# A change to a kernel

A Trainium2 kernel in raw Bass. Each change is traced through the code before it is run; then its result is given, and at the end why.

## The inputs

From the reference program:

~~~python
D_MODEL = 1024
BATCH = 1
SEQ = 256
DEPTH = 2
DA_HEADS = 4
DA_HEAD_DIM = 64
DA_WIDTH = DA_HEADS * 2 * DA_HEAD_DIM
CONV_CH = 512
CONV_WIDTH = 31
SB_HEADS = 8
SB_HEAD_DIM = 64
SB_WIDTH = SB_HEADS * SB_HEAD_DIM
N_BRANCH = 3
Q_BLOCK = 128
ROPE_THETA = 10000.0
MAX_POS_OFFSET = 1024
EPS = 1e-6
NEG_INF = -1e30
IN_SIZES = (DA_WIDTH, DA_WIDTH, DA_WIDTH, 2 * CONV_CH, SB_WIDTH, SB_WIDTH, SB_WIDTH, N_BRANCH * D_MODEL)
IN_COLS = sum(IN_SIZES)
IN_SPLITS = tuple(int(v) for v in np.cumsum(IN_SIZES)[:-1])
N_EXPERTS = 64
TOP_K = 8
N_GROUPS = 8
TOPK_GROUPS = 4
EXPERT_FF = 256
SHARED_FF = 256
ROUTED_SCALE = 2.5
EXPERT_BLOCK = 128
CTX_LEN = 256
GRID_W = 64
N_EVEN = (DEPTH + 1) // 2
N_ODD = DEPTH // 2
M_HEADS = 4
M_HEAD_DIM = D_MODEL // M_HEADS
M_WIDTH = M_HEADS * M_HEAD_DIM
M_CHUNK = 128
M_CONV = 3
P_WINDOWS = (2, 4, 8, 16)
P_GROUPS = len(P_WINDOWS)
P_GROUP_DIM = D_MODEL // P_GROUPS
P_WIDTH = P_GROUPS * P_GROUP_DIM
AB_WIDTH = M_WIDTH + P_WIDTH
def setup_inputs(seed=0):
    out = dict(first_inputs(seed))
    for name, value in second_inputs(seed + 1).items():
        if name != "x":
            out[name + "_2"] = value
    return out
def setup_inputs(seed=0):
    import zlib
    import numpy as np
    out = dict(_drawn_inputs(seed))
    spreads = {}
    factors = {'norm_mix_g': 4.078,
     'qn_g': 5.141,
     'kn_g': 6.735,
     'lam_q1': 4.167,
     'lam_k1': 6.063,
     'subln_g': 4.576,
     'b_dw': 5.315,
     'conv_ln_g': 6.273,
     'conv_ln_b': 8.0,
     'b_proj_b': 5.381,
     'g_pre_2': 3.778,
     'g_post_2': 7.163,
     'ab_mnorm_2': 22.421,
     'ab_pool_scale_2': 8.0,
     'c_sink_2': 64.0,
     'lam_q2': 2.858}
    for name, (base, spread) in spreads.items():
        noise = np.random.default_rng([zlib.crc32(name.encode()), seed]).standard_normal(out[name].shape)
        drawn = base * np.exp(spread * noise) if base else spread * noise
        out[name] = __import__('jax').numpy.asarray(drawn.astype(out[name].dtype))
    for name, factor in factors.items():
        out[name] = (out[name] * factor).astype(out[name].dtype)
    return out
~~~

## The kernel

This version passes the check below. Parts that the changes do not touch are left out, as marked.

~~~python
import itertools
import math
from contextlib import ExitStack
import numpy as np
import concourse.bass as bass
from concourse import mybir
F32 = mybir.dt.float32
F32R = mybir.dt.float32r
I32 = mybir.dt.int32
U32 = mybir.dt.uint32
ALU = mybir.AluOpType
ACT = mybir.ActivationFunctionType
AX = mybir.AxisListType.X
P = 128
D = 1024
# ... lines 16 to 20 left out
EXPERTS = 64
# ... lines 22 to 47 left out
def passes():
# ... lines 49 to 56 left out
    assert sorted(r for of in out for r, _ in of) == list(range(EXPERTS))
# ... lines 58 to 61 left out
def make_consts():
# ... lines 63 to 90 left out
    before = np.where(p[:, None] < p[None, :], 0.0, NEG)
# ... lines 92 to 97 left out
    e = np.arange(EXPERTS)
    ahead = np.where(e < FIXED, 65536 * (FIXED - e), 0) + 63 - e
    add("ahead_row", np.broadcast_to(ahead[None, :], (P, EXPERTS)))
    add("ahead", np.concatenate([ahead, np.zeros(P - EXPERTS)])[:, None])
    add("row", p[:, None])
    add("spare", np.array([SLOTS - room_for(r) for r in range(EXPERTS)] + [0] * (P - EXPERTS))[:, None])
# ... lines 104 to 137 left out
    def also(self, *key):
        assert key not in self.table, key
        self.table[key] = (self.sem, self.n)
    def all(self):
        return self.sem, self.n
class Kit:
    def __init__(self, nc, ctx, I, consts, out):
        self.nc, self.ctx, self.I, self.consts, self.out = nc, ctx, I, consts, out
        self.te, self.ac, self.ve, self.gp, self.sp = nc.tensor, nc.scalar, nc.vector, nc.gpsimd, nc.sync
        self.ev, self.ps = {}, {}
        self.pe = Signal(self.sem("matmul_done"), "pe", self.ev, self.ps)
        self.act = Signal(self.sem("act_done"), "act", self.ev, self.ps)
# ... lines 150 to 161 left out
        self.items, self.flat, self.after = [], {}, {}
# ... lines 163 to 168 left out
    def bank(self, *until, only=None):
        if only is None:
            only = self.rot[self.turn % len(self.rot)]
            self.turn += 1
        for key in self.until[only]:
            sem, value = yield key
            if self.te_seen.get(sem.name, 0) < value:
                self.te.wait_ge(sem, value)
                self.te_seen[sem.name] = value
        self.until[only] = until
        return self.banks[only]
# ... lines 180 to 185 left out
        if self.over or (self.need is not None and self.need not in K.ev):
# ... lines 187 to 193 left out
def run(K, programs, lasting=()):
# ... lines 195 to 215 left out
def meet(K, eng, own, name, wait=True):
# ... lines 217 to 222 left out
def products(te, o, pairs, first=True, last=True, lax=False):
    for i, (l, r) in enumerate(pairs):
        ins = te.matmul(o, l, r, start=(first and i == 0), stop=(last and i == len(pairs) - 1), skip_group_check=lax)
    return ins
class Arena:
    def __init__(self, K, at=0):
        self.K, self.at = K, at
# ... lines 230 to 239 left out
def memory(K):
    nc, ctx = K.nc, K.ctx
    late = CONST_COLS["band"][0]
    K.cst = K.sb("cst", [P, late + 2048])
    K.cst_place = K.cst[:, late:late + 2048]
    K.ring_t = K.sb("ring", [P, UNITS * UNIT])
    K.x_halves = K.sb("xT", [P, 2, 8, 256])
    K.xT = K.x_halves[:, 1]
    K.hT_at = nc.sbuf_base
    K.hT = K.sb("hT", [P, 4096])
    K.par = K.sb("par", [P, 938])
    K.by_rank = [K.sb("by_rank", [P, EXPERTS])[:, :].bitcast(I32)] * LAYERS
    K.ar_at = nc.sbuf_base
    K.ar = K.sb("ar", [P, AR_COLS])
    K.banks = [ctx.enter_context(nc.psum_tensor(f"ps{i}", [P, 512], F32)) for i in range(8)]
    K.wdw = [K.sb(f"wdw{l}", [P, 124]) for l in range(LAYERS)]
    K.pmisc = K.sb("pmisc", [P, P])
    K.turns = K.sb("turns", [P, 512])
    K.cosT, K.sinT = K.turns[:, 0:256], K.turns[:, 256:512]
    K.turns_kept = nc.dram_tensor("turns_kept", (P, 512), F32).ap()
    K.hc_kept = nc.dram_tensor("hc_kept", (P, 2048), F32).ap()
    K.ctx_parts = nc.dram_tensor("ctx_parts", (P, 512 * len(FILL)), F32).ap()
    K.landed = [K.sem(f"ring_landed{i}") for i in range(2 * UNITS)]
    K.direct_kept = nc.dram_tensor("direct_kept", (8, D), F32).ap()
    K.s_direct, K.n_direct = [K.sem(f"direct_row_kept{n}") for n in range(3)], [0] * 3
    K.s_direct_col, K.n_direct_col = K.sem("direct_cols"), 0
    K.mod_kept = [nc.dram_tensor(f"mod_kept{i}", (8, D), F32).ap() for i in range(4)]
    K.s_more = [[K.sem(f"more_landed{l}{i}") for i in range(2)] for l in range(LAYERS)]
    K.more = [[Signal(K.sem(f"more_{n}{l}"), n, K.ev, K.ps) for n in ("pe", "act", "dve")] for l in range(LAYERS)]
    K.h = K.hT[:, 0:2048].rearrange("p (k t) -> p k t", k=8)
    K.merged = K.hT[:, 2048:4096].rearrange("p (k t) -> p k t", k=8)
    K.ident, K.ones = C(K, "ident"), C(K, "ones")
# ... lines 272 to 277 left out
    K.craw = col(24).rearrange("p (c k) -> p c k", c=3)
    K.cact = col(24).rearrange("p (c k) -> p c k", c=3)
    K.bmod = [col(48).rearrange("p (j k) -> p j k", j=6) for _ in range(LAYERS)]
    K.bmod2 = [col(24).rearrange("p (j k) -> p j k", j=3) for _ in range(2)]
    K.gmix, K.gffn, K.gpre, K.gpost = [[col(8) for _ in range(2)] for _ in range(4)]
    K.brow = [col(64) for _ in range(LAYERS)]
    K.bgate, K.sink = col(4), col(16)
    K.mods = [col(48).rearrange("p (c j k) -> p c j k", c=1, j=6) for _ in range(LAYERS)]
    K.mods2 = [col(48).rearrange("p (c j k) -> p c j k", c=2, j=3) for _ in range(2)]
    K.neglam, K.sublnS = [[col(1) for _ in range(LAYERS)] for _ in range(2)]
    K.lams, K.lexp = col(4), col(4)
    K.amix, K.affn = [[col(8) for _ in range(LAYERS)] for _ in range(2)]
    K.sc2, K.gt2 = [[col(16).rearrange("p (s k) -> p s k", s=2) for _ in range(2)] for _ in range(2)]
    K.e_x, K.t_x = [[col(MORE)] * LAYERS for _ in range(2)]
    K.e_int = [col(1).bitcast(I32) for _ in range(LAYERS)]
    K.n_int = [col(1).bitcast(I32) for _ in range(LAYERS)]
    K.ctx_st = col(4)
# ... lines 295 to 297 left out
def k_major(flat, n, k=8):
    return flat[:, 0:k * n].rearrange("p (k n) -> p k n", k=k)
# ... lines 300 to 304 left out
def in_turn(l):
    out = []
    for p, of in enumerate(PASS):
# ... lines 308 to 311 left out
        out += [(p + 0.7, p + 1, "w2", r) for r, _ in of]
# ... lines 313 to 328 left out
def ring_plan(K):
    I = K.I
    def cols(key, w, c0, n, units):
        src = w.rearrange("(p k) n -> p k n", k=8)[:, :, c0:c0 + n]
        K.plan(key, units, [(lambda f: k_major(f, n), src)])
    def gate(l, b, after=((), ())):
        for q in range(2):
            cols(("in", l, 4 + b, q), I["w_in"][l], (4 + b) * D + q * 512, 512, 2)
            direct(l, after[q])
    def direct(l, ns):
        for _, j_l, j, q in direct_items(l, ns):
            cols(("mod", j_l, j, q), I["w_mod"][j_l], j * D + q * 512, 512, 2)
    def half(key, w, q):
        src = w.rearrange("(k p) n -> p k n", k=8)[:, 4 * q:4 * q + 4, :]
        K.plan(key, 2, [(lambda f: k_major(f, D, 4), src)])
    def rows(key, w, k, units):
        src = w.rearrange("(c p) n -> p c n", c=k)
        K.plan(key, units, [(lambda f: k_major(f, src.shape[2], k), src)])
    def shared(l):
        K.plan(("up", l, EXPERTS), 2, [(lambda f: f[:, 0:UNIT], I["ws1"][l].rearrange("(p k) f -> p (k f)", k=8)),
                                       (lambda f: f[:, UNIT:2 * UNIT], I["ws3"][l].rearrange("(p k) f -> p (k f)", k=8))])
        K.plan(("down", l, EXPERTS), 1, [(lambda f: k_major(f, D, 2), I["ws2"][l].rearrange("(j p) n -> p j n", j=2))])
    def experts(l):
# ... lines 352 to 355 left out
        consts = [("used", kind, 0, r)] if l else [("ctx_turned", 3)]
        for _, _, name, r in in_turn(l):
            (kind, u), last = where[name, r]
            if name == "fill":
                n, g = FILL[r]
                src = abw.rearrange("(p k) n -> p k n", k=8)[:, :, FILL_COL[n] * D + g * 256:FILL_COL[n] * D + g * 256 + 256]
                part = (lambda f: k_major(f, 256)), src
            else:
                part = (lambda f: f[:, 0:UNIT]), (name, 2 if name == "w2" else 8)
            if kind == "ring":
                place = kind, u
            else:
                place = K.cst_place if kind == "consts" else K.wbuf[u // 2][:, u % 2, :]
                place = place, [("used", last[0], l, last[1])] if last else wide[u // 2] if kind == "wide" else consts
            K.plan((name, l, r), 1, [part], place)
    def ctx_parts(key, first, n):
        K.after[key] = [("ctx_parts_kept",)]
        K.plan(key, 1, [(lambda f: f[:, 0:n * 512], K.ctx_parts[:, first * 512:(first + n) * 512])])
    abw = I["ab_w_in_2"][0]
    def mod(name, l, j):
        for q in range(2):
            cols((name, l, j, q), I["w_mod" if name == "mod" else "w_mod_2"][l], j * D + q * 512, 512, 2)
    for j in (1, 0):
        mod("mod", 0, j)
    for l in range(LAYERS):
        for key in early_at(l, "norm"):
            mod(*key)
        for b, after in ((1, ("va", "ua")), (2, ("ug", "qc")), (0, (None, "qk")), (3, (None, "vc"))):
            for q in range(2):
                cols(("in", l, b, q), I["w_in"][l], b * D + q * 512, 512, 2)
# ... lines 386 to 400 left out
        cols(("router", l), I["w_router"][l], 0, EXPERTS, 1)
# ... lines 402 to 406 left out
    cols(("gates",), abw, 7 * D, 16, 1)
    for g in range(4):
        if g > 0:
            ctx_parts(("ctx_pool", g), FILL.index(("pin", g)), 2)
        cols(("pin", g), abw, 5 * D + g * 256, 256, 1)
        cols(("pgate", g), abw, 6 * D + g * 256, 256, 1)
        if g == 1:
            rows(("poolw",), I["ab_pool_w_2"][0].rearrange("g c d -> (g c) d"), 8, 1)
    for h in range(4):
        for n, b in (("q", 0), ("k", 1), ("v", 2), ("o", 3), ("z", 4)):
            if n in ("q", "v"):
                ctx_parts(("ctx_qk" if n == "q" else "ctx_head", h), FILL.index((n, h)), 2 if n == "q" else 3)
            cols((n, h), abw, b * D + h * 256, 256, 1)
    for j in (1, 0):
        rows(("about", j), I["ab_w_out_2"][0, j * D:(j + 1) * D, :], 8, 4)
# ... lines 422 to 424 left out
    cols(("ckv",), cw, D, 512, 2)
    cols(("cz",), cw, D + 512, D, 4)
    rows(("cout",), I["c_w_out_2"][0], 8, 4)
    pos, live = 0, []
    K.loads = []
    def ring(key, pos, units, parts):
# ... lines 431 to 433 left out
        K.flat[key] = K.ring_t[:, pos * UNIT:(pos + units) * UNIT]
        K.loads.append((key, [("used", *x[2]) for x in under] + K.after.get(key, []), [(dst(K.flat[key]), src) for dst, src in parts]))
        return pos + units
    for key, units, parts, place in K.items:
        if place is None:
            pos = ring(key, pos if pos + units <= UNITS else 0, units, parts)
        elif not isinstance(place[0], str):
            K.flat[key] = place[0]
# ... lines 442 to 448 left out
def sp_program(K):
# ... lines 450 to 455 left out
    for n, (key, under, parts) in enumerate(K.loads):
        if key[0] in ("w1", "w3", "w2") and key[2] >= FIXED and key[1:] not in expert:
            sp.wait_ge(*(yield ("ranked", key[1])))
            expert[key[1:]] = sp.value_load(K.by_rank[key[1]][0:1, key[2]:key[2] + 1], min_val=0, max_val=EXPERTS - 1)
# ... lines 460 to 462 left out
        for dst, src in parts:
            if key[0] in ("w1", "w3", "w2"):
# ... lines 465 to 476 left out
    K.rows, K.lamrow, K.posi = arena(3, P), arena(8, 64), arena(256)
    K.posf, K.ang, K.rn, K.wrap = [arena(256) for _ in range(4)]
    K.rt0 = arena(2, 1024)
    K.xin = K.hT[:, 0:2048].rearrange("p (i d) -> p i d", i=2)
    I = K.I
    K.misc, at = [], 0
    K.misc_rows = []
# ... lines 484 to 501 left out
    K.n_rows = at
    K.PM = {k: K.pmisc[:, o:o + n] for k, o, n in K.misc}
def act_params(K):
    ac, I = K.ac, K.I
# ... lines 506 to 510 left out
    I = K.I
    K.gp.wait_ge(*(yield ("ring", "mod", 0, 0, 1)))
    def load(dst, src, slow=False):
        K.gp.dma_start(dst, src, allow_slow_non_contiguous=slow).then_inc(K.s_par, 16)
# ... lines 515 to 538 left out
def late_consts(K):
    late = CONST_COLS["band"][0]
    K.gp.wait_ge(*(yield ("used", *K.where[1]["consts"][:1], 1, K.where[1]["consts"][1])))
# ... lines 542 to 545 left out
def pe_mod_rows(K, name, l, j, col, only=None, busy=0):
    te = K.te
    for q in range(2):
        w = k_major(K.flat[name, l, j, q], 512)
# ... lines 550 to 558 left out
        K.pe.also("used", name, l, j, q)
# ... lines 560 to 563 left out
    te = K.te
# ... lines 565 to 643 left out
def direct_weights(K, item):
    return k_major(K.flat[item], 512)
# ... lines 646 to 659 left out
def pe_direct(K, l, ns, only=None):
    te = K.te
    for item in direct_items(l, ns):
# ... lines 663 to 668 left out
        K.pe.also("used", *item)
# ... lines 670 to 718 left out
def act_ctx_sums(K):
# ... lines 720 to 725 left out
    ac.activation(st[:, 2:4], st[:, 0:2], ACT.Ln, bias=C(K, "eps"), scale=1.0 / D).then_inc(*K.act())
# ... lines 727 to 759 left out
    te = K.te
# ... lines 761 to 789 left out
    te = K.te
# ... lines 791 to 853 left out
def act_norm_sum(K, tag, c0, n, sq, r, before, table=True):
# ... lines 855 to 863 left out
    ac.activation(r, K.ps["norm_sum", tag][:, 0:n], ACT.Ln, bias=C(K, "eps"), scale=1.0 / D).then_inc(*K.act())
# ... lines 865 to 873 left out
def act_norm(K, tag, c0, n, h, shift, sq, r, before, table=True):
# ... lines 875 to 881 left out
        ins = K.te.matmul(b[:, 0:n], K.ones, sq[:, k, :], start=(k == 0), stop=(k == 7))
# ... lines 883 to 896 left out
    K.sq8, K.r1 = arena(8, 256), arena(256)
    arena = Arena(K)
    K.qR, K.kR = arena(4, 256), arena(4, 256)
    K.va, K.vc = arena(2, 512), arena(2, 512)
    K.hpad, K.acc = arena(4, 286), arena(4, 256)
    K.qc, K.kc = K.merged[:, 0:4, :], K.merged[:, 4:8, :]
    keep = arena.at
    K.q_raw, K.q_sq, K.q_t1, K.q_r = [[arena(2, 256) for _ in range(2)] for _ in range(4)]
    arena = Arena(K, keep)
    K.oa, K.oc = arena(4, 256), arena(4, 256)
    K.diff = [dict(s=arena(2, 256), a=arena(256), st=arena(8), at=arena(3, P), o=arena(256)) for _ in range(2)]
    K.stick_z, K.stick_e = [[arena(384) for _ in range(2)] for _ in range(2)]
    K.lnm, K.lnr = arena(256), arena(256)
    K.gate_b = arena(8, 256)
    both = K.gate_b.rearrange("p k t -> p (k t)")
    K.rt1 = [both[:, n * 1024:(n + 1) * 1024] for n in range(2)]
    K.mcol = [arena(8, 8) for _ in range(6)]
    K.cact2 = arena(8, 32)
    K.direct_rows = [arena(P) for _ in range(3)]
    K.gate_a = K.x_halves[:, 0]
    K.ob = K.hpad[:, :, 0:256]
    arena = Arena(K)
    K.f_y, K.sg = [arena(256) for _ in range(3)], arena(8, 256)
def mix_ready(K, l):
    return (lambda k: ()) if l == 0 else (lambda k: (("res", l - 1, k), ("res", l - 1, k + 1)))
def in_halves(K, l, b):
    return [k_major(K.flat["in", l, b, q], 512) for q in range(2)]
def pe_pair(te, b, w, h, c0):
    for c in range(2):
        ins = products(te, b[:, c * 256:(c + 1) * 256],
                       [(w[:, kk, c0 + c * P:c0 + (c + 1) * P], h[:, kk, :]) for kk in range(8)])
    return ins
def pe_projections(K, l):
# ... lines 930 to 943 left out
    K.pe.also("used", "in", l, 1, 0)
# ... lines 945 to 949 left out
    K.pe.also("used", "in", l, 1, 1)
# ... lines 951 to 958 left out
    K.pe.also("used", "in", l, 2, 0)
# ... lines 960 to 964 left out
    K.pe.also("used", "in", l, 2, 1)
    yield from pe_mod_early(K, l, "qc")
    w = in_halves(K, l, 0)
    for it in range(4):
# ... lines 969 to 972 left out
        if it % 2 == 1:
            K.pe.also("used", "in", l, 0, it // 2)
# ... lines 975 to 984 left out
    K.pe.also("used", "in", l, 3, 0)
# ... lines 986 to 990 left out
    K.pe.also("used", "in", l, 3, 1)
# ... lines 992 to 1060 left out
def dve_conv(K, l, n0, n1):
    ve = K.ve
    for n in range(n0, n1):
        k, c = divmod(n, 4)
# ... lines 1065 to 1363 left out
def pe_beside(K, l):
    te, h, turn = K.te, K.h, itertools.cycle((5, 4))
    for br in range(2):
        w = in_halves(K, l, 4 + br)
        for k in range(8):
# ... lines 1369 to 1373 left out
            if k % 4 == 3:
                K.pe.also("used", "in", l, 4 + br, k // 4)
# ... lines 1376 to 1394 left out
def pe_merge(K, l):
# ... lines 1396 to 1398 left out
    for br, o in enumerate((K.oa, K.ob, K.oc)):
        if br > 1:
            w = in_halves(K, l, 4 + br)
            for k in range(8):
# ... lines 1403 to 1407 left out
                if k % 4 == 3:
                    K.pe.also("used", "in", l, 4 + br, k // 4)
                yield from pe_direct(K, l, DIRECT_MERGE.get(k, ()))
        w = k_major(K.flat["proj", l, br], D, 4)
# ... lines 1412 to 1418 left out
        K.pe.also("used", "proj", l, br)
# ... lines 1420 to 1423 left out
    w = [k_major(K.flat["out", l, q], D, 4) for q in range(2)]
# ... lines 1425 to 1433 left out
    for q in range(2):
        K.pe.also("used", "out", l, q)
# ... lines 1436 to 1460 left out
    ve.wait_ge(*own())
    pieces = dve_direct(K, l, range(4, 8))
    for br in range(3):
        if br == 1 and l == 1:
            dve_scales2(K, 0)
        if br == 1 and l == 0:
            dve_scale(K, K.sc2[0][:, 0, :], K.mods2[0][:, 0, 1, :], K.gpre[0])
            K.dve.also("ctx_scale")
        if br == 2:
            while (yield from step(pieces)):
                pass
        for k in range(8):
            if br < 2:
                yield from step(pieces)
            ve.wait_ge(*(yield ("proj_ps", l, br, k)))
            ve.wait_ge(*(yield ("gate", l, br, k)))
            ps, sg, y = K.ps["proj_ps", l, br, k][:, 0:256], K.sg[:, k, :], K.f_y[n % 3]
            if br == 0:
                ve.tensor_tensor(K.merged[:, k, :], K.gate_a[:, k, :], ps, ALU.mult).then_inc(*K.dve("proj", l, br, k))
                K.dve.also("merged", l, br, k)
                continue
            n += 1
            if br == 1:
                ins = ve.scalar_tensor_tensor(y, ps, K.PM["b_proj_b", l][:, k:k + 1], sg, ALU.add, ALU.mult)
            else:
                ins = ve.tensor_tensor(y, sg, ps, ALU.mult)
            ins.then_inc(*K.dve("proj", l, br, k))
            ve.wait_ge(*own())
            ve.tensor_tensor(K.merged[:, k, :], K.merged[:, k, :], y, ALU.add).then_inc(*K.dve("merged", l, br, k))
    yield from dve_direct_bias(K, direct_parts(l)[:3])
    ve.wait_ge(*own())
    for k in range(8):
        ve.wait_ge(*(yield ("out_ps", l, k)))
        x = K.xT[:, k, :]
        ve.scalar_tensor_tensor(x, K.ps["out_ps", l, k][:, 0:256], K.mods[l][:, 0, 2, k:k + 1], x, ALU.mult,
                                ALU.add).then_inc(*K.dve("mix_out", l, k))
        if k == 5:
            yield from dve_direct_bias(K, direct_parts(l)[3:])
def pool_branches(K, l):
    if l == 0:
        yield from pool_ctx(K)
    yield from pool_mods(K, l, BEFORE_ROPE[l] + 1, len(early_parts(l)))
    yield from pool_direct(K, l, range(3))
def pool_merge(K, l):
    K.ev["end", ("branches", l), "pool"] = K.pool.all()
    yield from pool_direct(K, l, range(3, 8))
def moe_memory(K):
    arena = Arena(K)
    K.mk, K.posm = arena(2, 64), arena(2, 64)
    K.count, K.below = arena(1), arena(P)
    K.tok_w = arena(2, 64, 2)
    K.slot = arena(PASSES + 1, 2)
    K.posm_r, K.tok_w_r, K.count_r, K.order = arena(2, 64), arena(2, 64, 2), arena(1), arena(64)
    K.listed = arena(2, 4)
    keep = arena.at
    K.sc, K.bi, K.rep = arena(2, 64), arena(2, 64), arena(2, 64)
    K.s8, K.gs8, K.rank = arena(16, 8), arena(2, 8), arena(2, 8)
    K.cmp1, K.cmp2 = arena(2, 8, 8), arena(2, 8, 8)
    K.top8, K.den = arena(2, 8), arena(2)
    assert arena.at <= keep + 2048
    arena = Arena(K, -(-keep // 8) * 8)
    K.x_b = arena(8, 256)
    first = arena.at
    K.f_s, K.wT, K.o_hi, K.o_lo = arena(2, 256), arena(2, 256), arena(1024), arena(1024)
    exact = K.nc.alloc_sbuf_tensor_at("exact_parts", [P, 3072], F32R, offset=K.ar_at + 4 * first)
    K.f_r = exact[:, 0:512].rearrange("p (i s) -> p i s", i=2)
    K.wT_r = exact[:, 512:1024].rearrange("p (b t) -> p b t", b=2)
    K.o_hi_r, K.o_lo_r = exact[:, 1024:2048], exact[:, 2048:3072]
    u_g = arena(512)
    K.u_b, K.g_b, K.t_b = u_g[:, 0:256], u_g[:, 256:512], arena(256)
    K.more_at, K.more_tok_w, more = arena(2, 2), arena(2, 2, 2), arena(640)
    K.more_one = more[:, 512:640].rearrange("p (b e) -> p b e", b=2)
    K.more_pick = more[:, 0:512].rearrange("p (b a n) -> p b a n", b=2, a=2)
    arena = Arena(K, max(arena.at, AR_COLS - 2 * 4096))
    K.wbuf = [arena(2, 2048) for _ in range(2)]
    K.gs, K.ss = [K.o_hi[:, n:n + 512].rearrange("p (j t) -> p j t", j=2) for n in (0, 512)]
    exact = K.nc.alloc_sbuf_tensor_at("exact_rows", [P, 4096], F32R, offset=K.hT_at)
    K.hx_hi_r, K.hx_lo_r = [exact[:, n:n + 2048].rearrange("p (i d) -> p i d", i=2) for n in (2048, 0)]
    K.hx_hi, K.hx_lo = K.hx_hi_r.bitcast(F32), K.hx_lo_r.bitcast(F32)
    K.y_s = K.hT[:, 0:2048].rearrange("p (i d) -> p i d", i=2)
    K.ctx_raw = K.cst_place.rearrange("p (i d) -> p i d", i=2)
    K.hc = K.gate_a
    room = K.more_pick.rearrange("p b a n -> p (b a n)")
    K.turned_lists = u_g.rearrange("p (a n) -> p a n", a=4)
    K.key_row, K.perm = K.more_one[:, 0, :], K.more_one[:, 1, :]
    at = [0]
    def take(n):
        at[0] += n
        return room[:, at[0] - n:at[0]]
    K.nb, K.t1, K.upto = take(1), take(1), take(64)
    K.se, K.nrow, K.over = take(P).rearrange("p (a e) -> p a e", a=2), take(64), take(64)
def weights_down(K, l, r, j, q):
    return k_major(K.flat["w2", l, r], D, 2)[:, j, q * 512:(q + 1) * 512]
def pe_moe_start(K, l):
    te, h = K.te, K.h
    yield from pe_norm(K, ("ffn", l), 256, K.sq8)
    w = k_major(K.flat["router", l], EXPERTS)
    rb = yield from K.bank(("logits", l), only=7)
    te.wait_ge(*(yield ("ring", "router", l)))
    for kk in range(8):
        te.wait_ge(*(yield ("h", ("ffn", l), kk, 0)))
        ins = te.matmul(rb[0:64, 0:256], w[:, kk, :], h[:, kk, :], start=(kk == 0), stop=(kk == 7))
    ins.then_inc(*K.pe("logits_ps", l, ps=rb))
    K.pe.also("used", "router", l)
    w = K.flat["up", l, EXPERTS][:, 0:2 * UNIT].rearrange("p (m k f) -> p m k f", m=2, k=8)
    te.wait_ge(*(yield ("ring", "up", l, EXPERTS)))
    for j, bank in enumerate((4, 5)):
        b = yield from K.bank(("shared_g", l, j), only=bank)
        products(te, b[:, 0:256], [(w[:, 0, kk, j * P:(j + 1) * P], h[:, kk, :]) for kk in range(8)])
        if j == 0:
            rb = yield from K.bank(("scores", l), only=6)
            te.wait_ge(*(yield ("logits", l)))
            for i in range(2):
                ins = te.transpose(rb[:, i * 64:(i + 1) * 64], K.t_b[0:64, i * P:(i + 1) * P], K.ident[0:64, 0:64])
            ins.then_inc(*K.pe("logits_turned", l, ps=rb))
        products(te, b[:, 256:512], [(w[:, 1, kk, j * P:(j + 1) * P], h[:, kk, :])
                                     for kk in range(8)]).then_inc(*K.pe("shared_up", l, j, ps=b))
    K.pe.also("used", "up", l, EXPERTS)
    for i in range(2):
        for q in range(2):
            b = yield from K.bank(("hx_lo", l, i, q), only=(6, 4, 5, 3)[2 * i + q])
            for k in range(4):
                ins = te.transpose(b[:, k * P:(k + 1) * P], h[:, 4 * q + k, i * P:(i + 1) * P], K.ident)
            ins.then_inc(*K.pe("h_turned", l, i, q, ps=b))
    b = yield from K.bank(("places", l), ("counted", l), only=7)
    te.wait_ge(*(yield ("chosen", l)))
    products(te, b[:, 0:64], [(K.below, K.rep[:, 0, :])])
    products(te, b[:, 64:128], [(K.ones, K.rep[:, 0, :]), (K.below, K.rep[:, 1, :])])
# ... lines 1589 to 1610 stand in the diff
    for p in range(2):
        ins = yield from pe_slots(K, l, p, b, 2 * p)
    ins.then_inc(*K.pe("slot_ps", l, 0))
    K.pe.also("slot_ps", l, 1)
def pe_lists_turned(K, l):
    te = K.te
    b = yield from K.bank(("lists_turned", l))
    te.wait_ge(*(yield ("places", l)))
    for i in range(2):
        te.transpose(b[0:64, i * P:(i + 1) * P], K.posm[:, i, :], K.ident)
    for i in range(2):
        ins = te.transpose(b[0:64, (2 + i) * P:(3 + i) * P], K.mk[:, i, :], K.ident)
    ins.then_inc(*K.pe("lists_ps", l, ps=b))
def pe_lists_ranked(K, l):
    te, perm = K.te, K.perm[0:64, 0:64]
    b = yield from K.bank(("ranked_kept", l))
    te.wait_ge(*(yield ("perm", l)))
    products(te, b[:, 256:320], [(C(K, "row")[0:64, 0:1].to_broadcast([64, P]), perm)])
    products(te, b[0:64, 320:321], [(perm, K.count[0:64, :])])
    te.wait_ge(*(yield ("lists_turned", l)))
    for a in range(4):
        ins = te.matmul(b[:, a * 64:(a + 1) * 64], K.turned_lists[0:64, a, :], perm, start=True, stop=True)
    ins.then_inc(*K.pe("ranked_ps", l, ps=b))
def act_moe_start(K, l):
    ac = K.ac
    yield from act_norm(K, ("ffn", l), 256, 256, K.h, [K.mods[l][:, 0, 3, :]], K.sq8, K.r1,
                        lambda k: (("mix_out", l, k), ("mix_out", l, k + 1)))
    ac.wait_ge(*(yield ("logits_ps", l)))
    ac.activation(K.t_b[0:64, :], K.ps["logits_ps", l][0:64, 0:256], ACT.Copy).then_inc(*K.act("logits", l))
    ac.wait_ge(*(yield ("logits_turned", l)))
    ac.activation(K.sc, K.ps["logits_turned", l][:, 0:128].rearrange("p (i e) -> p i e", i=2),
                  ACT.Sigmoid).then_inc(*K.act("scores", l))
    for j in range(2):
        ac.wait_ge(*(yield ("shared_up", l, j)))
        ac.activation(K.ss[:, j, :], K.ps["shared_up", l, j][:, 0:256], ACT.Silu).then_inc(*K.act("shared_silu", l, j))
    for i in range(2):
        for q in range(2):
            ac.wait_ge(*(yield ("h_turned", l, i, q)))
            ac.activation(K.hx_hi_r[:, i, q * 512:(q + 1) * 512], K.ps["h_turned", l, i, q][:, :],
                          ACT.Copy).then_inc(*K.act("hx_hi", l, i, q))
def dve_moe_start(K, l):
    ve, own = K.ve, K.dve.all
    dve_scale(K, K.affn[l], K.mods[l][:, 0, 4, :], K.gffn[l])
    ve.wait_ge(*own())
    yield from dve_norm(K, ("ffn", l), 256, 256, K.h, [K.affn[l]], K.r1)
    sc, bi, mk, posm, rep = K.sc, K.bi, K.mk, K.posm, K.rep
    s8, gs, rank, cmp1, cmp2, top8, den = K.s8, K.gs8, K.rank, K.cmp1, K.cmp2, K.top8, K.den
    ve.tensor_tensor(K.below, K.ones, C(K, "from_s"), ALU.subtract).then_inc(*K.dve())
    ve.wait_ge(*own())
    ve.wait_ge(*(yield ("scores", l)))
    ve.tensor_tensor(bi, sc, K.brow[l].unsqueeze(1).to_broadcast([P, 2, 64]), ALU.add).then_inc(*K.dve())
    ve.wait_ge(*own())
    for q in range(16):
        ve.max(s8[:, q, :], bi[:, q // 8, (q % 8) * 8:(q % 8) * 8 + 8]).then_inc(*K.dve())
    ve.wait_ge(*own())
    ve.tensor_tensor(gs.rearrange("p i g -> p (i g)"), s8[:, :, 0], s8[:, :, 1], ALU.add).then_inc(*K.dve())
    groups = [P, 2, 8, 8]
    tri8 = C(K, "tri8").rearrange("p (a b) -> p a b", a=8).unsqueeze(1).to_broadcast(groups)
    ga = gs.unsqueeze(3).to_broadcast(groups)
    gb = gs.unsqueeze(2).to_broadcast(groups)
    bv = bi.rearrange("p i (g e) -> p i g e", g=8)
    mv = mk.rearrange("p i (g e) -> p i g e", g=8)
    ve.wait_ge(*own())
    ve.tensor_tensor(cmp1, gb, ga, ALU.is_gt).then_inc(*K.dve())
    ve.tensor_tensor(cmp2, gb, ga, ALU.is_equal).then_inc(*K.dve())
    ve.wait_ge(*own())
    ve.tensor_tensor(cmp2, cmp2, tri8, ALU.mult).then_inc(*K.dve())
    ve.wait_ge(*own())
    ve.tensor_tensor(cmp1, cmp1, cmp2, ALU.add).then_inc(*K.dve())
    ve.wait_ge(*own())
    ve.tensor_reduce(rank, cmp1, AX, ALU.add).then_inc(*K.dve())
    ve.wait_ge(*own())
    ve.tensor_scalar(gs, rank, 3.5, None, ALU.is_lt).then_inc(*K.dve())
    ve.wait_ge(*own())
    ve.tensor_tensor(mv, bv, ga, ALU.mult).then_inc(*K.dve())
    ve.tensor_scalar(rank, gs, 1.0, 1.0e30, ALU.subtract, ALU.mult).then_inc(*K.dve())
    ve.wait_ge(*own())
    ve.tensor_tensor(mv, mv, rank.unsqueeze(3).to_broadcast(groups), ALU.add).then_inc(*K.dve())
    ve.wait_ge(*own())
    for i in range(2):
# ... lines 1691 to 1766 left out
def pe_selected(K, l, a, parts=range(4)):
    te = K.te
    for n in parts:
        b = yield from K.bank(("x", l, a, n))
        if n == 0:
            te.wait_ge(*(yield ("select", l, min(2 * a + 1, PASSES - 1))))
        if a == 0 and n % 2 == 0:
            for i in range(2):
                te.wait_ge(*(yield ("hx_lo", l, i, n // 2)))
        for k in (2 * n, 2 * n + 1):
            o, pairs = b[:, k % 2 * 256:k % 2 * 256 + 256], []
            for i in range(2):
                for part in (K.hx_hi_r, K.hx_lo_r):
                    pairs.append((part[:, i, k * P:(k + 1) * P], K.f_r[:, i, :]))
            ins = products(te, o, pairs)
        ins.then_inc(*K.pe("x_ps", l, a, n, ps=b))
def pe_up(K, l, p):
    te = K.te
    for name, read in (("w1", "silu"), ("w3", "g")):
# ... lines 1786 to 1791 left out
        w = {r: k_major(K.flat[name, l, r], 256) for r, _ in PASS[p]}
# ... lines 1793 to 1795 left out
                                stop=(kk == 7))
        ins.then_inc(*K.pe(name, l, p, ps=b))
        for r, _ in PASS[p]:
            K.pe.also("used", name, l, r)
def next_slots(p):
    return [n for n in (p + 2, p + 3) if p % 2 == 0 and n < PASSES]
def pe_turn(K, l, p):
    te = K.te
    b = yield from K.bank(("t", l, p), *(("slot", l, n) for n in next_slots(p)))
    for n in next_slots(p):
        ins = yield from pe_slots(K, l, n, b, 256 + 2 * (n - p))
        ins.then_inc(*K.pe("slot_ps", l, n))
    te.wait_ge(*(yield ("g", l, p)))
    for j in range(2):
        ins = te.transpose(b[:, j * P:(j + 1) * P], K.g_b[:, j::2], K.ident)
    ins.then_inc(*K.pe("turned", l, p, ps=b))
def pe_down(K, l, p):
    te = K.te
    for r, _ in PASS[p]:
        te.wait_ge(*(yield ("ring", "w2", l, r)))
    for q in range(2):
        b = yield from K.bank(("o_lo", l, p, q))
        if q == 0:
            te.wait_ge(*(yield ("t", l, p)))
        for j in range(2):
            for r, cols in PASS[p]:
                ins = te.matmul(b[cols, :], K.t_b[:, j * P + cols.start:j * P + cols.stop], weights_down(K, l, r, j, q),
                                start=(j == 0), stop=(j == 1))
        ins.then_inc(*K.pe("down", l, p, q, ps=b))
    for r, _ in PASS[p]:
        K.pe.also("used", "w2", l, r)
def pe_scatter(K, l, p):
    te = K.te
    te.wait_ge(*(yield ("w_turned", l, p)))
    for q in range(2):
        te.wait_ge(*(yield ("o_lo", l, p, q)))
        for i in range(2):
            for part in (K.o_hi_r, K.o_lo_r):
                ins = te.matmul(K.banks[2 * i + q][:, :], K.wT_r[:, p % 2, i * P:(i + 1) * P],
                                part[:, q * 512:(q + 1) * 512], start=False, stop=False, skip_group_check=True)
    ins.then_inc(*K.pe("scattered", l, p))
def pe_fill(K, l, n):
    te, (name, _) = K.te, FILL[n]
    w = k_major(K.flat["fill", l, n], 256)
    b = yield from K.bank(("ctx_part", n))
    te.wait_ge(*(yield ("ring", "fill", l, n)))
    if n == FILL_OF[l][0]:
        te.wait_ge(*(yield (("ctx_h", 7), ("ring", "hc"))[l]))
    for c in range(2):
        cols = slice(c * P, (c + 1) * P)
        ins = products(te, b[:, c * 256:c * 256 + 256], [(K.hc[:, kk, cols], w[:, kk, :]) if name in ("v", "o") else
                                                         (w[:, kk, cols], K.hc[:, kk, :]) for kk in range(8)])
    ins.then_inc(*K.pe("ctx_part_ps", n, ps=b))
    K.pe.also("used", "fill", l, n)
def act_fill(K, n):
    K.ac.wait_ge(*(yield ("ctx_part_ps", n)))
    if n == 0:
        K.ac.wait_ge(K.s_turns, 16)
    if n > 0:
        K.ac.wait_ge(K.s_parts, 16 * n)
    K.ac.activation(K.turns[:, :], K.ps["ctx_part_ps", n][:, :], ACT.Copy).then_inc(*K.act("ctx_part", n))
def pe_list_sums(K, l):
    te = K.te
    b = yield from K.bank(("list_summed", l), only=4)
    te.wait_ge(*(yield ("list_nb", l)))
    by_e = K.nb[0:64, 0:1].to_broadcast([64, P])
    products(te, b[:, 0:64], [(by_e, K.below[0:64, 0:64])])
    products(te, b[:, 64:128], [(by_e, K.upto[0:64, :])]).then_inc(*K.pe("list_sums", l, ps=b))
def pe_list_rows(K, l):
    te = K.te
    b = yield from K.bank(("list_rows", l), only=4)
    te.wait_ge(*(yield ("list_found", l)))
    for n in range(2):
        ins = te.matmul(b[:, n * 64:n * 64 + MORE], K.listed[0:MORE, n, 0:1].to_broadcast([MORE, P]),
                        K.ident[0:MORE, 0:MORE], start=True, stop=True)
    ins.then_inc(*K.pe("list_rows_ps", l, ps=b))
def pe_experts(K, l):
    for p in range(PASSES):
        a = p // 2 + 1 if p % 2 == 1 and p + 1 < PASSES else None
        late = len(PASS[p]) == 4 and a is not None
# ... lines 1876 to 1881 stand in the diff
        if a is not None:
            yield from pe_selected(K, l, a, range(ahead))
        yield from pe_turn(K, l, p)
        if p in FILL_AT[l] and not late:
            yield from pe_fill(K, l, FILL_AT[l][p])
        if p == LISTING + 1:
            yield from pe_list_sums(K, l)
        if p == LISTING + 5:
            yield from pe_list_rows(K, l)
        if a is not None:
            yield from pe_selected(K, l, a, range(ahead, 4))
        if p in FILL_AT[l] and late:
            yield from pe_fill(K, l, FILL_AT[l][p])
        yield from pe_down(K, l, p)
    yield from pe_scatter(K, l, PASSES - 1)
    K.rot, K.turn = list(range(8)), 0
    K.until = [(("y", l, 1, b % 2),) if b < 4 else (("res", l, 2 * b - 7),) for b in range(8)]
def act_experts(K, l):
    ac = K.ac
    def selected(a):
        for n in (0, 2):
            ac.wait_ge(*(yield ("x_ps", l, a, n)))
            ac.activation(K.x_b[:, 2 * n:2 * n + 2, :], K.ps["x_ps", l, a, n][:, :].rearrange("p (k s) -> p k s", k=2),
                          ACT.Copy).then_inc(*K.act("x", l, a, n))
    yield from selected(0)
    ac.wait_ge(*(yield ("lists_ps", l)))
    ac.activation(K.turned_lists[0:64], K.ps["lists_ps", l][0:64, :].rearrange("p (a n) -> p a n", a=4),
                  ACT.Copy).then_inc(*K.act("lists_turned", l))
    for p in range(PASSES):
        ac.wait_ge(*(yield ("w1", l, p)))
        if p > 0:
            ac.wait_ge(*(yield ("g", l, p - 1)))
        ac.activation(K.u_b, K.ps["w1", l, p][:, 0:256], ACT.Silu).then_inc(*K.act("silu", l, p))
        late = len(PASS[p]) == 4 and p % 2 == 1 and p + 1 < PASSES
        if p in FILL_AT[l] and not late:
            yield from act_fill(K, FILL_AT[l][p])
        if p % 2 == 1 and p + 1 < PASSES:
            yield from selected(p // 2 + 1)
        if p in FILL_AT[l] and late:
            yield from act_fill(K, FILL_AT[l][p])
        ac.wait_ge(*(yield ("slot", l, p)))
        for q in range(2):
            ac.wait_ge(*(yield ("down", l, p, q)))
            if p > 0 and q == 0:
                ac.wait_ge(*(yield ("scattered", l, p - 1)))
            ac.activation(K.o_hi_r[:, q * 512:(q + 1) * 512], K.ps["down", l, p, q][:, :], ACT.Copy,
                          scale=K.slot[:, p, 1:2]).then_inc(*K.act("o_hi", l, p, q))
def dve_select(K, l, p):
    ve, s = K.ve, K.f_r
    posm = K.posm if p < FIXED // 2 else K.posm_r
    if p >= 2:
        ve.wait_ge(*(yield ("slot_ps", l, p - 2)))
        ve.wait_ge(*(yield ("x_ps", l, p // 2 - 1, 3)))
    for r, cols in PASS[p]:
        for i in range(2):
            ve.tensor_scalar(s[:, i, in_pair(p, cols)], C(K, "iota")[:, 0:cols.stop - cols.start],
                             posm[:, i, r:r + 1], None, ALU.is_equal).then_inc(*K.dve())
    K.dve.also("select", l, p)
def dve_slots(K, l, p):
    K.ve.wait_ge(*(yield ("slot_ps", l, p)))
    K.ve.tensor_copy(K.slot[:, p, :], K.ps["slot_ps", l, p]).then_inc(*K.dve("slot", l, p))
def choose(K, dve, lists, x0, s):
    ve, iota = K.ve, C(K, "iota")[:, 0:SLOTS]
    one, at = K.more_one, K.more_at
    pick = K.more_pick.rearrange("p b a (i e) -> p b a i e", i=2)
    posm, mk, e_x, t_x = lists
    for b in range(2):
        x, n = x0 + b, slice(b * SLOTS, (b + 1) * SLOTS)
        ve.tensor_scalar(one[:, b], iota, e_x[:, x:x + 1], None, ALU.is_equal).then_inc(*dve())
        ve.tensor_copy(K.more_tok_w[:, b, :, 0], C(K, "token")).then_inc(*dve())
        for a, src in enumerate((posm, mk)):
            ve.wait_ge(*dve.all())
            ve.tensor_tensor(pick[:, b, a], src, one[:, b].unsqueeze(1).to_broadcast([P, 2, 64]),
                             ALU.mult).then_inc(*dve())
            ve.wait_ge(*dve.all())
            dst = at[:, b, :] if a == 0 else K.more_tok_w[:, b, :, 1]
            ve.tensor_reduce(dst, pick[:, b, a], AX, ALU.add).then_inc(*dve())
        ve.wait_ge(*dve.all())
        ve.tensor_scalar(at[:, b, :], at[:, b, :], t_x[:, x:x + 1], None, ALU.subtract).then_inc(*dve())
        ve.wait_ge(*dve.all())
        for i in range(2):
            ve.tensor_scalar(s[:, i, n], iota, at[:, b, i:i + 1], None, ALU.is_equal).then_inc(*dve())
def dve_listing(K, l):
# ... lines 1965 to 1991 left out
    ve.tensor_scalar(found, found, float(EXPERTS - 1), None, ALU.min).then_inc(*K.dve())
# ... lines 1993 to 1996 left out
    ve.tensor_scalar(over, C(K, "iota")[0:MORE, 0:EXPERTS], found, None, ALU.is_equal).then_inc(*K.dve())
# ... lines 1998 to 2006 left out
    for at, room in ((FIXED, SLOTS), (FIXED + ALONE, -SLOTS), (NARROW, -SLOTS // 2)):
        ve.wait_ge(*own())
        ve.tensor_scalar(t2, found, at - 0.5, float(room), ALU.is_gt, ALU.mult).then_inc(*K.dve())
# ... lines 2010 to 2019 left out
def dve_experts(K, l):
# ... lines 2021 to 2036 left out
    for p in range(PASSES):
# ... lines 2038 to 2048 left out
        if p > 0:
            ve.wait_ge(*(yield ("down", l, p - 1, 1)))
# ... lines 2051 to 2060 left out
        for q in range(2):
# ... lines 2062 to 2065 left out
            ve.scalar_tensor_tensor(K.o_lo_r[:, cols], K.ps["down", l, p, q][:, :], K.slot[:, p, 1:2],
# ... lines 2067 to 2087 left out
def sp_beyond(K, l, x):
    sp = K.sp
    experts = [sp.value_load(K.e_int[l][x + u:x + u + 1, 0:1], min_val=0, max_val=EXPERTS - 1) for u in range(2)]
# ... lines 2091 to 2095 left out
    for u in range(2):
        sp.dma_start(K.wbuf[u][:, 0, :], expert_weights(K, l, experts[u], "w2", 2)).then_inc(K.s_more[l][u], 16)
# ... lines 2098 to 2116 left out
def pe_beyond(K, l, x):
# ... lines 2118 to 2145 left out
    for q, bank in enumerate((o0, o1)):
        for j in range(2):
            for u in range(2):
                w2 = k_major(K.wbuf[u][:, 0, :], D, 2)
                ins = te.matmul(bank[BOTH[u], :], K.t_b[:, j * P + u * SLOTS:j * P + (u + 1) * SLOTS],
                                w2[:, j, q * 512:(q + 1) * 512], start=(j == 0), stop=(j == 1))
# ... lines 2152 to 2207 left out
def second_memory(K):
# ... lines 2209 to 2241 left out
    flat = K.x_halves.rearrange("p s k t -> p (s k t)")
    K.x_tok, K.ctx_tok = [flat[:, n:n + 2048].rearrange("p (i d) -> p i d", i=2) for n in (0, 2048)]
# ... lines 2244 to 2250 left out
    K.squares = flat[:, 2048:2560]
    K.gain_row = K.nc.dram_tensor("gain_row", (3, D), F32).ap()
# ... lines 2253 to 2261 left out
def pe_scan(K):
    te, h = K.te, K.h2
    w = K.flat["gates",][:, 0:128].rearrange("p (k n) -> p k n", k=8)
# ... lines 2265 to 2267 left out
    K.pe.also("used", "gates")
# ... lines 2269 to 2348 left out
def pe_pools(K):
    te, h = K.te, K.h2
    begun = {}
    for name, tag in (("pin", "pool_in"), ("pgate", "pool_gate")):
        w = k_major(K.flat[name, 0], 256)
# ... lines 2354 to 2361 left out
    pw = k_major(K.flat["poolw",], 256)
# ... lines 2363 to 2372 left out
    for g in range(4):
        w = k_major(K.flat["pin", g], 256)
        for c in range(2):
# ... lines 2376 to 2385 left out
            if c == 1:
                K.pe.also("used", "pin", g)
# ... lines 2388 to 2394 left out
        w = k_major(K.flat["pgate", g], 256)
        for c in range(2):
# ... lines 2397 to 2401 left out
            if c == 1:
                K.pe.also("used", "pgate", g)
    yield from mixed(3)
    K.pe.also("used", "poolw")
    while (yield from step(scan)):
        pass
def act_pools(K):
# ... lines 2409 to 2412 left out
    for g in range(4):
        for c in range(2):
# ... lines 2415 to 2420 left out
            else:
# ... lines 2422 to 2424 left out
                ac.activation(K.pad[n % 2][:, 0, 8:264], K.flat["ctx_pool", g][:, c * 256:c * 256 + 256],
# ... lines 2426 to 2430 left out
        for c in range(2):
            ac.wait_ge(*(yield ("pgate_ps", g, c)))
            if g > 0:
                ac.wait_ge(*(yield ("yp", g - 1, c)))
                ac.activation(K.pool_gate[c][:, 0:256], K.flat["ctx_pool", g][:, 512 + c * 256:768 + c * 256],
# ... lines 2436 to 2438 left out
                if c == 1:
                    K.act.also("used", "ctx_pool", g)
# ... lines 2441 to 2524 left out
def pe_project(K, n, hd, c):
    w = k_major(K.flat[n, hd], 256)
# ... lines 2527 to 2531 left out
    if c == 1:
        K.pe.also("used", n, hd)
def pe_outer(K, hd):
    te, h = K.te, K.h2
    w = k_major(K.flat["o", hd], 256)
# ... lines 2537 to 2542 left out
    K.pe.also("used", "o", hd)
    w = k_major(K.flat["z", hd], 256)
# ... lines 2545 to 2550 left out
    K.pe.also("used", "z", hd)
# ... lines 2552 to 2573 left out
def pe_heads(K):
# ... lines 2575 to 2578 left out
    for hd in range(4):
# ... lines 2580 to 2585 left out
        w = k_major(K.flat["v", hd], 256)
# ... lines 2587 to 2591 left out
        K.pe.also("used", "v", hd)
# ... lines 2593 to 2627 left out
def act_heads(K):
# ... lines 2629 to 2631 left out
    for hd in range(4):
        ac.wait_ge(*(yield ("ring", "ctx_qk", hd)))
        for n in ("q", "k"):
            for c in range(2):
# ... lines 2636 to 2642 left out
                ac.activation(K.upad[:, 0, 1:257], K.flat["ctx_qk", hd][:, at:at + 256], ACT.Copy).then_inc(*K.act())
# ... lines 2644 to 2646 left out
        K.act.also("used", "ctx_qk", hd)
        ctx = K.flat["ctx_head", hd]
# ... lines 2649 to 2681 left out
        K.act.also("used", "ctx_head", hd)
# ... lines 2683 to 2769 left out
def pe_about_half(K, t, j):
    y, w = (K.ym, K.yp)[j], k_major(K.flat["about", j], D)
# ... lines 2772 to 2792 left out
def pe_about(K):
# ... lines 2794 to 2797 left out
    for t in range(1, 4):
# ... lines 2799 to 2802 left out
        if t == 3:
            K.pe.also("used", "about", 1)
        yield from pe_about_half(K, t, 0)
    K.pe.also("used", "about", 0)
    K.rot, K.turn = list(range(8)), 0
def act_about_norm(K, t):
# ... lines 2809 to 2814 left out
    ac.activation(st[:, 3:4], st[:, 2:3], ACT.Ln, bias=C(K, "eps"), scale=1.0 / D).then_inc(*K.act())
    ac.wait_ge(*K.act.all())
    ac.activation(st[:, 3:4], st[:, 3:4], ACT.Exp, scale=-0.5).then_inc(*K.act("ab_rstd", t))
def act_next_norm(K, t):
# ... lines 2819 to 2824 left out
    ac.activation(st[:, 5:6], st[:, 4:5], ACT.Ln, bias=C(K, "eps"), scale=1.0 / D).then_inc(*K.act())
# ... lines 2826 to 2896 left out
def pe_attention_start(K):
    te, h = K.te, K.h2
    hx = h[:, :, 256:512]
    for n in range(8):
        w = k_major(K.flat["cq", n // 2], 256)
# ... lines 2902 to 2909 left out
        if n % 2 == 1:
            K.pe.also("used", "cq", n // 2)
# ... lines 2912 to 2915 left out
    w = k_major(K.flat["ckv",], 512)
# ... lines 2917 to 2930 left out
    K.pe.also("used", "ckv")
# ... lines 2932 to 2977 left out
def pe_gate_z(K):
    te, hx = K.te, K.h2[:, :, 256:512]
    w = k_major(K.flat["cz",], D)
    te.wait_ge(*(yield ("ring", "cz")))
    for ch in range(8):
# ... lines 2983 to 2989 left out
        if ch == 7:
            K.pe.also("used", "cz")
# ... lines 2992 to 3130 left out
def out_pair(K, i, q, c):
    w = k_major(K.flat["cout",], D)
# ... lines 3133 to 3139 left out
def pe_output(K, i, banks):
# ... lines 3141 to 3150 left out
    if i == 1:
        K.pe.also("used", "cout")
def act_output(K, i):
# ... lines 3154 to 3161 left out
    ac.activation(an[:, 3:4], an[:, 1:2], ACT.Ln, bias=an[:, 2:3], scale=1.0 / D).then_inc(*K.act())
    ac.wait_ge(*K.act.all())
    ac.activation(an[:, 3:4], an[:, 3:4], ACT.Exp, scale=-0.5).then_inc(*K.act("y_rstd", i))
def dve_output(K, i):
# ... lines 3166 to 3168 left out
    for q in range(2):
        ve.wait_ge(*(yield ("y_sq", i, q)))
        if q == 0:
            ve.scalar_tensor_tensor(an[:, 2:3], an[:, 0:1], 1.0 / D, C(K, "eps"), ALU.mult,
# ... lines 3173 to 3266 left out
w_proj_a w_dw b_dw conv_ln_g conv_ln_b w_proj_b b_proj_b w_proj_c w_out w_router b_router w1 w3 w2 ws1 ws3 ws2
c_2 ctx_2 c_ctx_2 w_mod_2 b_mod_2 g_pre_2 g_post_2 ab_w_in_2 ab_b_gate_2 ab_conv_2 ab_mnorm_2 ab_pool_w_2
ab_pool_scale_2 ab_w_out_2 c_w_in_2 c_sink_2 c_w_out_2""".split()
def kernel(**inputs):
# ... lines 3271 to 3281 left out
    out = nc.dram_tensor("out_0", (1, 256, D), F32, kind="ExternalOutput").ap()
# ... lines 3283 to 3285 left out
~~~

## The check

Each version is built for the chip and then run in the instruction-level simulator with its race detector on. The run must end, and the outputs must be finite and agree with the reference within bounds. A version can fail by a data race, a semaphore race, a deadlock, NaN or inf, wrong values, a read of memory that it has not written, or a refusal by the build. The simulator fills memory that was never written with NaN and refuses most reads of bytes that still belong to an earlier tile.

## Change 1, to the kernel above

~~~diff
--- before.py
+++ after.py
@@ -1589,22 +1589,22 @@
     products(te, b[:, 192:256], [(K.ones, K.rep[:, i, :]) for i in range(2)])
     products(te, b[0:64, 128:129], [(K.rep[:, i, :], K.ones[:, 0:1])
                                     for i in range(2)]).then_inc(*K.pe("ranks", l, ps=b))
-    w2 = k_major(K.flat["down", l, EXPERTS], D, 2)
     te.wait_ge(*(yield ("ring", "down", l, EXPERTS)))
     te.wait_ge(*(yield ("shared_g", l, 1)))
-    for n in range(4):
-        i, q = divmod(n, 2)
-        yb = yield from K.bank(only=n)
+    yield from pe_shared_down(K, l, 0)
+    yield from pe_first_slots(K, l)
+    yield from pe_selected(K, l, 0)
+    yield from pe_lists_turned(K, l)
+def pe_shared_down(K, l, i):
+    te, w2 = K.te, k_major(K.flat["down", l, EXPERTS], D, 2)
+    for q in range(2):
+        yb = yield from K.bank(only=2 * i + q)
         for j in range(2):
             ins = te.matmul(yb[:, :], K.gs[:, j, i * P:(i + 1) * P], w2[:, j, q * 512:(q + 1) * 512], start=(j == 0),
                             stop=False, skip_group_check=True)
-        if n == 1:
-            yield from pe_first_slots(K, l)
-            yield from pe_selected(K, l, 0)
-            yield from pe_lists_turned(K, l)
-    ins.then_inc(*K.pe("shared_down", l))
-    K.pe.also("used", "down", l, EXPERTS)
-    yield from pe_lists_ranked(K, l)
+    ins.then_inc(*K.pe("shared_down", l, i))
+    if i == 1:
+        K.pe.also("used", "down", l, EXPERTS)
 def pe_first_slots(K, l):
     K.rot, K.turn = [4, 5, 6, 7], 0
     b = yield from K.bank(("slot", l, 0), ("slot", l, 1))
@@ -1876,6 +1876,9 @@
         if late:
             yield from pe_scatter(K, l, p - 1)
         yield from pe_up(K, l, p)
+        if p == 0:
+            yield from pe_lists_ranked(K, l)
+            yield from pe_shared_down(K, l, 1)
         if not late and p > 0:
             yield from pe_scatter(K, l, p - 1)
         ahead = 2 if late else 1
~~~

### Trace

1. The hunks, in order.
 a. `pe_moe_start`: the four-trip loop over banks 0..3 becomes `pe_shared_down(K, l, 0)` (banks 0, 1), followed by `pe_first_slots`, `pe_selected(K, l, 0)` and `pe_lists_turned`. The banks 2, 3 half and `pe_lists_ranked` leave this function.
 b. New `pe_shared_down(K, l, i)`: it reads `K.gs[:, j, i*P:(i+1)*P]` and `w2`, and writes PSUM banks `2*i+q`. The event `("shared_down", l)` becomes `("shared_down", l, i)`. `("used", "down", l, EXPERTS)` is recorded at i = 1.
 c. `pe_experts`: at p = 0, after `pe_up(K, l, 0)`, come `pe_lists_ranked` (a rotating bank, `K.turned_lists`, `K.perm`, `K.count`) and `pe_shared_down(K, l, 1)`.

2. Matmul coverage in `pe_shared_down`. For i=0, q=0,1 gives banks 0, 1. For i=1 it gives banks 2, 3. The old `divmod(n, 2)` gave the same pairs. Each bank gets `start=(j == 0)` for its first product and `stop=False`, so each bank's written-bits are cleared once and then accumulated upon. The half for banks 2, 3 must precede the first scatter, which adds with `start=False`. That scatter is guarded by `if not late and p > 0` (or `if late`, where `late` needs `a is not None`, hence odd p). The earliest is therefore at p = 1, after p = 0 has issued `pe_shared_down(K, l, 1)`. TensorE matmuls complete in program order according to the Trainium skill's page "TensorE: Matmul & The Clock Gate", so the start in banks 2, 3 comes before any scatter. This closes.

3. `K.bank(only=2*i+q)`: the waits are those in `self.until[only]`, the same banks as before and only later in program order. `K.bank` with `only` does not touch `turn`. No rotation effect comes from this function.

4. `K.gs` and its storage. `K.gs, K.ss` are views of `K.o_hi` columns 0:512 and 512:1024, and `o_hi_r` covers the same bytes. Could ACT overwrite `gs` before the delayed read? ACT's first write is `ac.activation(K.o_hi_r[:, q*512:...])` at p = 0, after `ac.wait_ge(*(yield ("down", l, p, q)))`. That event is attached to a matmul of `pe_down(K, l, 0)`, which TensorE issues after `pe_shared_down(K, l, 1)`. In-order completion makes the `down` increment imply that the `gs` reads are finished. Closed. `gs` was complete before both halves if the wait on `("shared_g", l, 1)` covers it, and that wait is kept before the first half.

5. Rotating banks. `pe_first_slots` sets `K.rot, K.turn = [4, 5, 6, 7], 0`: slot takes bank 4, x parts 0..3 take 5, 6, 7, 4, and lists_turned takes 5.
 Before: ranked 6, w1 7, w3 4, turn 5.
 After: w1 6, w3 7, ranked 4, turn 5 (`pe_up` acquiring one bank per name is implied by its `ps=b`; its acquiring line is left out).
 From the turn bank on, the rotation agrees with the old one. Ranked now needs `("x", l, 0, 3)` on bank 4. The x evacuations at odd parts are in left-out DVE lines, so their order against the wait for `ranked_ps` cannot be checked. The new w1 matmuls read every k chunk of `K.x_b`, so part 3 must be evacuated for pass 0 in any case.

6. The moved reads of `pe_lists_ranked`. Its lines: `te.wait_ge(*(yield ("lists_turned", l)))`, then for a = 0..3 `te.matmul(b[:, a*64:(a+1)*64], K.turned_lists[0:64, a, :], perm, ...)`.
 Storage: `u_g = arena(512)`, `K.u_b, K.g_b = u_g[:, 0:256], u_g[:, 256:512]`, and `K.turned_lists = u_g.rearrange("p (a n) -> p a n", a=4)`, so each a covers 128 columns.
 Thus a = 0, 1 are exactly `u_b` columns 0:256, and a = 2, 3 are exactly `g_b`.
 Writers of `u_b`: ACT writes `K.turned_lists[0:64]` after `lists_ps`, signalling `lists_turned`. Then, at p = 0, ACT runs:
 `ac.wait_ge(*(yield ("w1", l, p)))`
 `ac.activation(K.u_b, K.ps["w1", l, p][:, 0:256], ACT.Silu)`
 The wait on `("g", l, p - 1)` applies only for p > 0.
 Question: does anything hold this Silu until the ranked matmuls have read a = 0, 1?

7. The old order, on TensorE: lists_turned, shared half, ranked matmuls, then w1 of pass 0. The `w1` increment came after the ranked matmuls completed, so ACT's wait on `w1` also covered their read of `u_g`.
 The new order, on TensorE: lists_turned, w1 matmuls (increment `w1`), w3 matmuls, ranked matmuls. The `w1` increment fires while the reads of `turned_lists` are still ahead. ACT's stream between its `lists_turned` write and the Silu holds only that one wait. ACT never waits on `ranked_ps` there, and nothing in `pe_lists_ranked` holds ACT back.

8. Could a left-out wait in `pe_up` (lines 1786 to 1791) order them the safe way? A wait inside `pe_up` stands on TensorE before the ranked matmuls, so it cannot make ACT wait for them. If it waited for `silu`, the overwrite would simply be certain to come first. No printed wait on TensorE after `pe_up` names `silu` either: `lists_turned` and `perm` are earlier events, and bank 4 carries the x event. So ACT's write of `u_b` partitions 0..127 and TensorE's read of the same columns on partitions 0..63 are unordered.
 In time, w1's increment is followed by the w3 products of pass 0 before the ranked ones, so the Silu would normally land first and the ranked lists would be built from activations. The engines are independent processors that synchronise only through semaphores, as the Trainium skill's page "Trainium Architecture — The Big Picture" states. This is a write against a pending read with no edge.

9. The other half, `g_b` (a = 2, 3). DVE writes it for pass 0 after w3. DVE's order against `ranked_ps` is in left-out lines, so this part stays open and is not needed. `K.perm` lies in `K.more_one`, in `more`, not in `u_g`, so it does not share this fault.

10. Renamed event. Both calls of `pe_shared_down` use distinct keys, so `assert key not in self.table` holds for them. No printed line waits on `("shared_down", l)`. A left-out waiter would never be served, but none is visible.

11. Ring use of `down`. Its `used` mark now follows `pe_up` of pass 0. A stall would arise if a `w1` or `w3` weight of pass 0 were placed over that unit. `UNITS` and the placement lines are left out, so nothing printed shows it. Loads for ranks at or above `FIXED` wait for `ranked`, and pass 0 selects with `K.posm` because `p < FIXED // 2` holds there if `FIXED` is at least 2. The printed lines show no cycle.

12. Ranking. The shared product itself moves safely. The moved ranked matmuls lose the ordering that w1 gave them against ACT's Silu into the aliased `u_b`. It is present on every schedule in the sense that no wait separates the two accesses, and it is met in layer 0 at pass 0. Wrong rank lists would be its consequence, after the detector sees the race. Less likely alternatives are a stall on the renamed event or on the ring. The forecast is a data race on `u_g` between ACT and TensorE.

Verdict before the run: it fails with a data race (chance of passing: 3 in 100).

### Result

The version failed with a data race.

~~~text
RaceCondition: Single-core race (core 0)
WRITE(ar) without proper synchronization with prior op WRITE(ar) which is Activation instruction #228, but this WRITE is only synchronized with Activation instructions through #227.
Prior Instruction I-3027 : ACT Activation wait:S[matmul_done]>=191 out=[dt.float32@ar_set+6272:[[16339, 64], [1, 512]]] in=[dt.float32@ps5_set:[[512, 64], [1, 512]], 0, 1, 0] func=ActivationFunctionType.Copy  update:S[act_done]++1
Current Instruction I-3094 : ACT Activation wait:S[matmul_done]>=192 out=[dt.float32@ar_set+6272:[[16339, 128], [1, 256]]] in=[dt.float32@ps6_set:[[512, 128], [1, 256]], 0, 1, 0] func=ActivationFunctionType.Silu  update:S[act_done]++1
~~~

## Trying a fix

The message names two ACT writes to `ar` at +6272. The prior one, I-3027, is the Copy into `K.turned_lists`; it is Activation #228 and waits for `matmul_done` 191. The current one, I-3094, is the pass 0 Silu into `K.u_b`, the first 256 columns of those lists. It waits for 192, which covers ACT only through #227. Before the change, the ranked matmuls waited for `lists_turned` and preceded `w1`, so the wait for `w1` ordered the Copy and its readers. The call of `pe_lists_ranked` after `pe_up` removed that. Step 7 found the same lost order for the pending reads. The Silu must wait for `ranked_ps`. A wait in `act_experts` keeps the new TensorE order; it also covers `g_b`, whose product likely waits for the Silu.

~~~diff
--- before.py
+++ after.py
@@ -1915,4 +1915,6 @@
         if p > 0:
             ac.wait_ge(*(yield ("g", l, p - 1)))
+        else:
+            ac.wait_ge(*(yield ("ranked_ps", l)))
         ac.activation(K.u_b, K.ps["w1", l, p][:, 0:256], ACT.Silu).then_inc(*K.act("silu", l, p))
         late = len(PASS[p]) == 4 and p % 2 == 1 and p + 1 < PASSES
~~~

The wait for `ranked_ps` follows the matmuls that waited for `lists_turned`, so it orders the Silu after both the Copy and the reads of `u_g`. The new risk is a cycle: the ranked matmuls need `perm`, bank 4's `("x", l, 0, 3)` and the w3 products, none of which should need this Silu. Left-out DVE waits, and the ring's release of `down`, could still hide a second fault, but a pass is the likelier end. Chance of passing: 83 in 100.

The patched version passed the check.

The pass confirms that ACT's wait for `ranked_ps` at pass 0 orders its Silu after the Copy and after the matmuls that read the lists; the patched version was not run on a chip. It cures the fault and keeps the new TensorE order. It gives up an overlap: that Silu now waits behind the `w3` and ranked matmuls. That `g_b` is covered through the Silu remains a guess at left-out DVE lines.

## Why change 1 failed

The rule, from the message, is that two overlapping writes by ACT need a semaphore path or an explicit drain between them even though one engine makes both. Before the change, TensorE's wait for `lists_turned` carried that path into `w1`. Likely on a chip, not run: the `w3` products precede the ranked read of columns 0:256, so the Silu would overwrite those lists first.

The trace in hindsight. The forecast of a data race on `u_g` was right, but the pair that step 12 names, ACT against TensorE, is not the one reported. Steps 6 and 7 decided it: the lists alias `u_b`, and `w1` no longer follows `pe_lists_ranked`. The trace pursued only the TensorE read against the Silu. The reported pair is ACT's Copy against ACT's Silu, which step 6 lists side by side as writers without testing. The patched version orders both pairs with one wait. As it passed, the doubts on bank 4, the `shared_down` event and the ring (steps 5, 10, 11) came to nothing in this check. Those steps and step 9 rested on left-out lines.

To carry over. When a block is moved past another on one engine, list each wait and each access it carried, and check every pair of accesses to aliased buffers that relied on their old place, including two writes by the same other engine.
